# A change to a kernel

A Trainium2 kernel in Tile for eight cores. Each change is traced through the code before it is run; then its result is given, and at the end why.

## The inputs

From the reference program:

~~~python
D_MODEL = 1024
BATCH = 1
SEQ = 512
DEPTH = 2
N_HEADS = 8
N_KV_HEADS = 2
HEAD_DIM = 64
ATTN_WIDTH = N_HEADS * HEAD_DIM
KV_WIDTH = N_KV_HEADS * HEAD_DIM
WINDOW = 128
BLOCK = 128
ROPE_DIM = HEAD_DIM // 4
ROPE_THETA = 500000.0
CONV_WIDTH = D_MODEL - ATTN_WIDTH
CONV_K = 3
MIX_WIDTH = ATTN_WIDTH + CONV_WIDTH
IN_WIDTH = ATTN_WIDTH + 2 * KV_WIDTH + 3 * CONV_WIDTH
SPLITS = (ATTN_WIDTH, ATTN_WIDTH + KV_WIDTH, ATTN_WIDTH + 2 * KV_WIDTH,
          ATTN_WIDTH + 2 * KV_WIDTH + CONV_WIDTH, ATTN_WIDTH + 2 * KV_WIDTH + 2 * CONV_WIDTH)
N_EXPERT_GROUPS = 4
EXPERTS_PER_GROUP = 8
N_EXPERTS = N_EXPERT_GROUPS * EXPERTS_PER_GROUP
TOP_K = 2
D_EXPERT = 512
MOE_BLOCK = 256
EPS = 1e-6
NEG_INF = -1e30
kernel_name = "hymba_style_hybrid_encoder"
_drawn_inputs = setup_float32
def setup_float32(seed: int = 0) -> dict:
    key = jax.random.key(0)
    ks = jax.random.split(key, 17)
    f32 = jnp.float32
    nrm = lambda k, shape, scale: jax.random.normal(k, shape, f32) * scale
    res_scale = (2.0 * DEPTH) ** -0.5
    return {
        "x": nrm(ks[0], (BATCH, SEQ, D_MODEL), 1.0),
        "norm_mix": 1.0 + nrm(ks[1], (DEPTH, D_MODEL), 0.02),
        "w_in": nrm(ks[2], (DEPTH, D_MODEL, IN_WIDTH), D_MODEL ** -0.5),
        "attn_sink": nrm(ks[3], (DEPTH, N_HEADS), 0.5),
        "conv_w": nrm(ks[4], (DEPTH, CONV_K, CONV_WIDTH), CONV_K ** -0.5),
        "norm_attn_out": 1.0 + nrm(ks[5], (DEPTH, ATTN_WIDTH), 0.02),
        "norm_conv_out": 1.0 + nrm(ks[6], (DEPTH, CONV_WIDTH), 0.02),
        "w_out": nrm(ks[7], (DEPTH, MIX_WIDTH, D_MODEL), MIX_WIDTH ** -0.5 * res_scale),
        "norm_ffn": 1.0 + nrm(ks[8], (DEPTH, D_MODEL), 0.02),
        "w_router_group": nrm(ks[9], (DEPTH, D_MODEL, N_EXPERT_GROUPS), D_MODEL ** -0.5),
        "b_router_group": nrm(ks[10], (DEPTH, N_EXPERT_GROUPS), 0.01),
        "w_router_expert": nrm(ks[11], (DEPTH, D_MODEL, N_EXPERTS), D_MODEL ** -0.5),
        "b_router_expert": nrm(ks[12], (DEPTH, N_EXPERTS), 0.01),
        "w_expert_gate": nrm(ks[13], (DEPTH, N_EXPERTS, D_MODEL, D_EXPERT), D_MODEL ** -0.5),
        "w_expert_up": nrm(ks[14], (DEPTH, N_EXPERTS, D_MODEL, D_EXPERT), D_MODEL ** -0.5),
        "w_expert_down": nrm(ks[15], (DEPTH, N_EXPERTS, D_EXPERT, D_MODEL), D_EXPERT ** -0.5 * res_scale),
        "norm_final": 1.0 + nrm(ks[16], (D_MODEL,), 0.02),
    }
def setup_float32(seed=0):
    import zlib
    import numpy as np
    out = dict(_drawn_inputs(seed))
    spreads = {}
    factors = {'attn_sink': 8.0,
     'norm_attn_out': 3.4,
     'norm_conv_out': 3.776,
     'norm_ffn': 2.805,
     'b_router_group': 5.68,
     'b_router_expert': 5.755,
     'norm_final': 2.864}
    for name, (base, spread) in spreads.items():
        noise = np.random.default_rng([zlib.crc32(name.encode()), seed]).standard_normal(out[name].shape)
        drawn = base * np.exp(spread * noise) if base else spread * noise
        out[name] = __import__('jax').numpy.asarray(drawn.astype(out[name].dtype))
    for name, factor in factors.items():
        out[name] = (out[name] * factor).astype(out[name].dtype)
    return out
def setup_inputs():
    return {k: jnp.asarray(v).astype(jnp.bfloat16) for k, v in setup_float32(0).items()}
~~~

## The kernel

This version passes the check below. Parts that the changes do not touch are left out, as marked.

~~~python
import ml_dtypes
import numpy as np
import concourse.bass as bass
from concourse import mybir
F32 = mybir.dt.float32
BF = mybir.dt.bfloat16
U32 = mybir.dt.uint32
I32 = mybir.dt.int32
PAIR = 127
ALU = mybir.AluOpType
ACTF = mybir.ActivationFunctionType
AX = mybir.AxisListType
L = 2
# ... lines 14 to 16 left out
GROUPS = [list(range(8))]
MS = {mybir.EngineType.PE, mybir.EngineType.Activation, mybir.EngineType.DVE, mybir.EngineType.Pool}
# ... lines 19 to 27 left out
def _consts():
# ... lines 29 to 53 left out
    mprev = np.where(m >= k, np.float32(0), neg)
    mnext = np.where(m <= k, np.float32(0), neg)
# ... lines 56 to 66 left out
    slots = np.broadcast_to(np.arange(1, 257, dtype=np.float32)[None, :], (128, 256))
# ... lines 68 to 73 left out
def kernel(tc, ins, outs):
    nc = tc.nc
    out = outs[0]
    V, S, G, PE = nc.vector, nc.scalar, nc.gpsimd, nc.tensor
# ... lines 78 to 82 left out
    with es:
        const = es.enter_context(tc.tile_pool(name="const", bufs=1))
        wp = es.enter_context(tc.tile_pool(name="wp", bufs=1))
        ep = es.enter_context(tc.tile_pool(name="ep", bufs=4))
        big = es.enter_context(tc.tile_pool(name="big", bufs=1))
        wk = es.enter_context(tc.tile_pool(name="wk", bufs=1))
        sm = es.enter_context(tc.tile_pool(name="sm", bufs=1))
        ps1 = es.enter_context(tc.tile_pool(name="ps1", bufs=1, space=bass.MemoryType.PSUM))
        ps2 = es.enter_context(tc.tile_pool(name="ps2", bufs=1, space=bass.MemoryType.PSUM))
# ... lines 92 to 108 left out
        def Bk(i, shape, dt=F32):
            t = banks[i][:] if i < 4 else pairs[(i - 4) // 2][:, (i % 2) * 512:(i % 2) * 512 + 512]
            if dt != F32:
                t = t.bitcast(dt)
            return shaped(t[0:shape[0], 0:int(np.prod(shape[1:]))], shape)
# ... lines 114 to 124 left out
        xr = big.tile([128, 512], BF, name="xr", tag="xr", bufs=1)
# ... lines 126 to 133 left out
        def fill(n):
            for _ in range(n):
                PE.matmul(banks[3][:, 384:512], zw[:], zw[:], start=True, stop=True)
        def warm(bank, n):
            for _ in range(n):
                PE.matmul(Bk(bank, [128, 4, 128]), zw[:], zw[:].unsqueeze(1).broadcast_to([128, 4, 128]), start=True, stop=True)
        wa = wp.tile([128, 8, 384], BF, name="wa")
# ... lines 141 to 144 left out
        with tc.manual_schedule(engines={mybir.EngineType.Activation, mybir.EngineType.SP, mybir.EngineType.Pool}):
# ... lines 146 to 171 left out
        eyeF, pairF, blkF = cf[:, 1024:1152], cf[:, 1152:1280], cf[:, 1280:1284]
# ... lines 173 to 175 left out
        eyeB, mprev, mnext, onesB = (cb[:, i * 128:(i + 1) * 128] for i in range(4))
        slots, upperB, startB = cb[:, 512:768], cb[:, 768:896], cb[0:2, 896:912]
        onesF = const.tile([128, 128], F32, name="onesF")
        V.memset(onesF[:], 1.0)
        def load_gvec(ap1d, nm, eng=S):
            t = wk.tile([128, 512], BF, name=nm, tag="gv", bufs=1)
            for h in range(2):
                eng.dma_start(out=t[h * 64:(h + 1) * 64, :],
                            in_=ap1d[h * 512:(h + 1) * 512].partition_broadcast(64))
            return t
        def rstd_of(ssq_ap, n, k):
            ms = sm.tile([128, k], F32, name="ms", tag=f"ms{k}")
            V.tensor_scalar(ms[:], ssq_ap, 1.0 / n, 1e-6, ALU.mult, ALU.add)
            rs = sm.tile([128, k], F32, name="rs", tag=f"rs{k}")
            G.tensor_tensor(rs[:], ms[:], nhalf[:, 0:k], ALU.pow)
            return rs
        def row_norm(x_t, g_t, out_dt=F32):
            junk = wk.tile([128, 512], F32, name="junk", tag="t2", bufs=10)
            ssp = sm.tile([128, 1], F32, name="ssp")
            S.activation(junk[:], x_t[:], ACTF.Square, accum_out=ssp[:])
            ps = P1([128, 1])
            PE.matmul(ps[:], pairF, ssp[:], start=True, stop=True)
            rs = rstd_of(ps[:], 1024.0, 1)
            hh = wk.tile([128, 512], out_dt, name="hh", tag="t2", bufs=10)
            V.scalar_tensor_tensor(hh[:], x_t[:], rs[:], g_t[:], ALU.mult, ALU.mult)
            return hh
        def load_wa(l, gate):
            nonlocal wa
            wa = wp.tile([128, 8, 384], BF, name="wa")
            V.tensor_copy(wa[0:1, 0, 0:2], gate)
# ... lines 206 to 209 left out
        late = [(xr[h * 64:(h + 1) * 64, :], ins["x"][0, bass.ds(pid * 64, 64), h * 512:(h + 1) * 512]) for h in range(2)]
        for l in range(L):
            late += [
                (wr2[:, l, :, 0:4], ins["w_router_group"][l].rearrange("(k p) n -> p k n", p=128)),
                (wr2[:, l, :, 8:40], ins["w_router_expert"][l].rearrange("(k p) n -> p k n", p=128)),
                (biasB[:, l, 0:4], ins["b_router_group"][l].partition_broadcast(64)),
                (biasB[:, l, 8:40], ins["b_router_expert"][l].partition_broadcast(64)),
# ... lines 217 to 219 left out
        rsB = wk.tile([128, 512], F32, name="rsB", tag="t2", bufs=10)
        for l in range(L):
            ycol = sb[:, l, 0:1]
            sneg = snegs[:, l:l + 1]
            wr = wr2[:, l]
            bias = biasB[:, l]
# ... lines 226 to 233 stand in the diff
                return wo
            wts = wts_next if l > 0 else {}
            def load_experts(specs, gate=None, wts=wts, l=l, geng=V):
                for nm, kk, src, ids in specs:
                    for i in ids:
                        t = ep.tile([128, kk, 4096 // kk], BF, name=nm)
                        if gate is not None:
                            geng.tensor_copy(t[0:1, 0, 0:2], gate)
                            gate = None
                        nc.sync.dma_start(out=t[:], in_=ins[src][l, bass.ds(pid + 8 * i, 1)].rearrange("o (k p) n -> p (o k) n", p=128))
                        wts[nm, i] = t
            if l == 0:
                GU = (("wg", 8, "w_expert_gate", range(4)), ("wu", 8, "w_expert_up", range(1)))
                WD = (("wu", 8, "w_expert_up", range(1, 4)),)
            else:
                GU = (("wg", 8, "w_expert_gate", range(2)), ("wu", 8, "w_expert_up", range(3, 4)),
                      ("wg", 8, "w_expert_gate", range(2, 3)))
                WD = (("wg", 8, "w_expert_gate", range(3, 4)), ("wd", 4, "w_expert_down", range(2)))
            WD2 = (("wd", 4, "w_expert_down", range(4) if l == 0 else range(2, 4)),)
            if l == 0:
                with tc.manual_schedule(engines={mybir.EngineType.SP}):
                    wo = load_wo()
                    for o, i in late:
                        nc.sync.dma_start(out=o, in_=i)
                    gff = load_gvec(ins["norm_ffn"][0], "gff", nc.sync)
                    load_experts(GU)
# ... lines 260 to 266 left out
                with tc.manual_schedule(engines=MS):
                    def xsq(tt, eng):
                        junk = wk.tile([128, 1024], BF, name="junk", tag="t2", bufs=10)
                        if eng is S:
                            S.activation(junk[:], xt[:, tt, :], ACTF.Square, accum_out=ssx[:, tt:tt + 1])
                        else:
                            eng.scalar_tensor_tensor(junk[:], xt[:, tt, :], 1.0, xt[:, tt, :], ALU.mult, ALU.mult,
                                                     accum_out=ssx[:, tt:tt + 1])
# ... lines 275 to 319 left out
            def proj(m, out, lo=0, hi=16):
                o = out if l == 0 else out.rearrange("p (r t) -> p r t", r=8)
                for n in range(lo, hi):
                    k, hl = n % 8, n // 8
                    ms = slice(m * 128, (m + 1) * 128)
                    if l == 0:
                        PE.matmul(o, waL[:, k, ms] if hl else waH[m][:, k, :], xT[:, k, :], start=(n == 0), stop=(n == 15))
                    else:
                        half, kk = n // 8, n % 4
# ... lines 329 to 331 left out
            if l > 0:
                rsB = wk.tile([128, 512], F32, name="rsB", tag="t2", bufs=10)
            ms = tc.manual_schedule(engines=MS)
            ms.__enter__()
            prs = Bk(3, [128, 512])
            if l == 0:
# ... lines 338 to 341 left out
                for k in range(8):
                    if k == 4:
                        S.copy(rsB[:], prs[:])
                    whi(1, k)
                wlo(1, range(6))
            else:
                warm(1, 4)
                proj(0, pj[0], 0, 4)
                pn = Bk(3, [64, 1])
                for half in range(2):
                    PE.matmul(pn[:], sqs[:, half], onesF[:, 0:1], start=(half == 0), stop=(half == 1))
                proj(0, pj[0], 4, 8)
                rsn = sm.tile([64, 3], F32, name="rsn")
                V.tensor_scalar(rsn[:, 0:1], pn[:], 1.0 / 1024, 1e-6, ALU.mult, ALU.add)
                G.tensor_tensor(rsn[:, 1:2], rsn[:, 0:1], nhalf[0:64, 0:1], ALU.pow)
                rsm = sm.tile([64, 2], BF, name="rsm")
                G.tensor_copy(rsm[:, 0:1], rsn[:, 1:2])
                G.tensor_tensor(rsm[:, 1:2], rsn[:, 1:2], rsm[:, 0:1], ALU.subtract)
                cc.remote_dma_broadcast_einops(rsr[:], rsm[:], remote_sem=cc.sems[4], repeat="R p f -> S p R f")
                ms.__exit__(None, None, None)
                cc.wait_inc(cc.sems[4], 16, acquire=[rsr[:]])
                ccr.__exit__(None, None, None)
                yx = big.tile([128, 4096], BF, name="yx", tag="ex", bufs=2)
                yT = yx[:, 0:1024].rearrange("p (r l t) -> p r l t", r=8, l=2)
                sr = yx[:, 1024:1056].bitcast(F32).rearrange("p (r t) -> p r t", r=8)
                ycc = tc.collective(replica_groups=GROUPS, shared_outs=[yT, sr], sems=2)
                cc = ycc.__enter__()
# ... lines 369 to 374 stand in the diff
                proj(2, pj[2], 2, 4)
                for r in range(8):
                    for hl in range(2):
# ... lines 378 to 390 stand in the diff
            if l == 0:
                proj(1, pj[1], 0, 8)
            else:
                proj(1, pj[1], 8, 10)
            PE.matmul(prot[:], permF, qk[:], start=True, stop=True)
# ... lines 396 to 403 stand in the diff
            if l == 0:
                wlo(2, range(3))
# ... lines 406 to 424 stand in the diff
            V.tensor_tensor(qkl[:], qk[:], qkh[:], ALU.subtract)
            V.tensor_copy(kh[:, 1, :], qkl[64:128, :])
            if l == 0:
                wlo(2, range(5, 8))
            vh = wk.tile([128, 2, 4, 64], BF, name="vh", tag="t2", bufs=10)
            geo = []
            for n in range(4):
                k0, k1 = max(0, n - 1), min(3, n + 1)
                geo.append((k0, k1 - k0 + 1))
            pss = {}
            def att_score(n):
                k0, nk = geo[n]
                W = nk * 128
                qs = slice(n * 128, (n + 1) * 128)
# ... lines 439 to 453 stand in the diff
            yp = wk.tile([128, 8, 2, 64], BF, name="yp", tag="t2", bufs=10)
            pr4 = wk.tile([128, 4, 400], F32, name="pr4", tag="hg", bufs=1)
            pth2 = wk.tile([128, 2, 2, 3, 128], BF, name="pth2", tag="hid")
            pys = [Bk(2 * (n % 2), [64, 512]) for n in range(4)]
            pq = Bk(1, [128, 4, 2])
            sqp = sm.tile([128, 16], F32, name="sqp")
            mxs = sm.tile([128, 4, 4], F32, name="mxs")
            pts, ptp = {}, {}
            def red(n):
                V.tensor_reduce(mxs[:, n, 0:1], pss[n], AX.X, ALU.min)
            def ex(n):
                W = geo[n][1] * 128
                S.activation(pr4[:, n, 0:W + 1], pss[n], ACTF.Exp, bias=mxs[:, n, 0:1], scale=-1.0, accum_out=mxs[:, n, 1:2])
            def rc(n):
                V.reciprocal(mxs[:, n, 2:3], mxs[:, n, 1:2])
                pts[n] = wk.tile([128, 2, 384], BF, name="pb", tag="t2", bufs=10)
            def phi(n):
                W = geo[n][1] * 128
                S.activation(pts[n][:, 0, 0:W], pr4[:, n, 0:W], ACTF.Copy, scale=mxs[:, n, 2:3])
            def plo(n):
                W = geo[n][1] * 128
                V.scalar_tensor_tensor(pts[n][:, 1, 0:W], pr4[:, n, 0:W], mxs[:, n, 2:3], pts[n][:, 0, 0:W],
                                       ALU.mult, ALU.subtract)
            def pturn(n):
                nk = geo[n][1]
                ptp[n] = pt = Bk((3, 1, 4, 6)[n], [128, 2, nk, 128], BF)
# ... lines 480 to 484 left out
            def att_out(n):
                k0, nk = geo[n]
                qs = slice(n * 128, (n + 1) * 128)
# ... lines 488 to 493 left out
            def yhi(n):
                qs = slice(n * 128, (n + 1) * 128)
                pyn = pys[n][:, qs].rearrange("p (s t) -> p s t", s=2)
                S.activation(yp[0:64, 2 * n:2 * n + 2, 0, :], pyn, ACTF.Copy, scale=ycol[0:64])
            def ysq(n):
                qs = slice(n * 128, (n + 1) * 128)
                S.activation(sq[0:64, qs], pys[n][:, qs], ACTF.Square)
            def ylo(n):
                qs = slice(n * 128, (n + 1) * 128)
# ... lines 503 to 520 left out
            if l == 0:
# ... lines 522 to 524 left out
                ycc = tc.collective(replica_groups=GROUPS, shared_outs=[yT, sr], sems=2)
                cc = ycc.__enter__()
                r1, r2 = cc.sems
# ... lines 528 to 533 left out
            ex(1)
            V.tensor_tensor(vh[:, 1], psv[:], vh[:, 0], ALU.subtract)
            plo(0)
            rc(1)
            S.copy(uS[64:128, :], pj[2][0:64, :])
            G.tensor_tensor(uS[64:128, :], uS[64:128, :], rs2[64:128, :], ALU.mult)
# ... lines 540 to 545 left out
            ex(2)
            evt(0, V)
            rc(2)
# ... lines 549 to 551 left out
            pturn(1)
            S.activation(cv[64:128, :], z[64:128, 0:512], ACTF.Copy, scale=sb[64:128, l, 1:2])
            ex(3)
            evt(1, V)
            att_out(0)
            plo(2)
# ... lines 558 to 564 stand in the diff
            yhi(0)
            V.scalar_tensor_tensor(cv[64:128, :], z[64:128, 2:514], sb[64:128, l, 3:4], cv[64:128, :], ALU.mult, ALU.add)
            G.tensor_tensor(cv[64:128, :], vb[64:128, :], cv[64:128, :], ALU.mult)
            evt(2, V)
            pturn(3)
            fill(10)
# ... lines 571 to 578 left out
            fill(12)
            yhi(2)
            ylo(2)
            S.activation(yp[64:128, :, 0, :], cvr, ACTF.Copy, scale=ycol[64:128])
            V.scalar_tensor_tensor(yp[64:128, :, 1, :], cvr, ycol[64:128], yp[64:128, :, 0, :], ALU.mult, ALU.subtract)
            yhi(3)
            ylo(3)
            cc.remote_dma_broadcast_einops(yT.rearrange("p r l t -> p r (l t)"), yp[:].rearrange("p s l t -> p (s l t)"),
                                           remote_sem=r1, rearrange="R p (S f) -> S p R f")
# ... lines 588 to 593 stand in the diff
                warm(3, 6)
            for h in range(2):
                for a in range(2):
                    V.tensor_copy(sqp[h * 64:(h + 1) * 64, :].rearrange("p (n a i) -> p n a i", n=4, a=2)[:, :, a, :],
                                  pq[a * 64:(a + 1) * 64])
            cc.remote_dma_broadcast_einops(sr, sqp[:], remote_sem=r2, rearrange="R p (S f) -> S p R f")
            ms.__exit__(None, None, None)
            cc.wait_inc(r1, 16, acquire=[yT])
            cc.wait_inc(r2, 16, acquire=[sr])
            ycc.__exit__(None, None, None)
            hs = big.tile([128, 4, 2, 2, 512], BF, name="hs", tag="ex", bufs=2)
            gtm = sm.tile([128, 4, 4], F32, name="gtm")
            HL = 2 if l == 0 else 1
            hcc = tc.collective(replica_groups=GROUPS, shared_outs=[hs[:, :, 0:HL], gtm[:]], sems=4)
            cc = hcc.__enter__()
            rg, rh0, rh1, rl = cc.sems
            def send_hs(hl, sem, hs_):
                for h in hs_:
                    cc.remote_dma_broadcast_einops(hs[:, :, hl, h, :], hp[h * 64:(h + 1) * 64, hl, :],
                                                   remote_sem=sem, repeat="R (a b) f -> S (R a) b f", sizes={"b": 4})
            load_experts(WD, yT[0:1, 7, 0, 0:2])
            ms = tc.manual_schedule(engines=MS)
            ms.__enter__()
            srd = sm.tile([128, 2], F32, name="srd")
            x1 = big.tile([128, 512], F32, name="x1", tag="x1")
            x1g = wk.tile([128, 512], F32, name="x1g", tag="t2", bufs=10)
            junk = wk.tile([128, 512], F32, name="junk", tag="t2", bufs=10)
            xg = wk.tile([128, 4, 2, 64], F32, name="xg", tag="t2", bufs=10)
            hr = wk.tile([128, 2, 4, 128], BF, name="hr", tag="t2", bufs=10)
            hp = wk.tile([128, 2, 512], BF, name="hp", tag="t2", bufs=10)
            ssp = sm.tile([128, 2], F32, name="ssp")
            plg = Bk(3, [64, 40])
            pss2 = Bk(0, [128, 1])
            pst2 = [Bk(1 + f, [128, 2, 2, 64]) for f in range(2)]
            gT = gcol[:, 16 + 8 * l:24 + 8 * l].rearrange("p (h j) -> p j h", h=2)
            def oproj(f, lo, hi):
                pA, pC = Bk(4 + 2 * f, [128, 256]), Bk(5 + 2 * f, [128, 256])
                for R in range(lo, hi):
# ... lines 632 to 637 left out
            def x1_half(f):
                cs = slice(f * 256, (f + 1) * 256)
# ... lines 640 to 706 left out
            cc.remote_dma_broadcast_einops(gtm[:], gdp[:], remote_sem=rg,
# ... lines 708 to 715 left out
            cc.wait_inc(rg, 16, acquire=[gtm[:]])
            cc.wait_inc(rh0, 16, acquire=[hs[:, :, 0, 0]])
            cc.wait_inc(rh1, 16, acquire=[hs[:, :, 0, 1]])
            if HL == 2:
                cc.wait_inc(rl, 32, acquire=[hs[:, :, 1]])
            hcc.__exit__(None, None, None)
            ms = tc.manual_schedule(engines=MS | {mybir.EngineType.SP})
# ... lines 723 to 735 left out
                slot = sm.tile([128, 4], F32, name="slot", bufs=2)
# ... lines 737 to 750 left out
            wg, wu, wd = ([wts[nm, i] for i in range(4)] for nm in ("wg", "wu", "wd"))
# ... lines 752 to 848 left out
            QS = (0, 2, 1, 3) if l == 0 else (0, 2, 1, 3)
# ... lines 850 to 864 left out
            def down_evac(dc, tag="t2", bank=None):
                pd = Bk(dc % 2 if bank is None else bank, [128, 2, 256])
                yT = wk.tile([128, 256], F32, name="yTs", tag=tag, bufs=10 if tag == "t2" else 3)
                if HL == 1:
                    S.copy(yT[:], pd[:, 0, :])
                else:
                    S.copy(yT[:], pd[:, 1, :])
                    V.tensor_tensor(yT[:], pd[:, 0, :], yT[:], ALU.add)
                return yT
            def down_turn(dc, yT):
                pt = Bk(DB[QS.index(dc // 2)][0], [128, 2, 2, 128])
                for st in range(2):
                    PE.transpose(pt[:, st, dc % 2, :], yT[:, st * 128:(st + 1) * 128], eyeF)
            def down_scale(q, ys):
                pt = Bk(DB[QS.index(q)][0], [128, 2, 256])
                qs = slice(q * 256, (q + 1) * 256)
                S.copy(ys[:, :, 0, qs], pt[:])
                if HL == 2:
                    V.tensor_tensor(ys[:, :, 1, qs], pt[:], ys[:, :, 0, qs], ALU.subtract)
            def down_quarter(q, hid, ys, dyn):
                yTs = []
                for dc in (2 * q, 2 * q + 1):
                    down_mm(dc, hid, dyn)
                    yTs.append(down_evac(dc, "t1"))
                for c in range(2):
# ... lines 890 to 896 stand in the diff
                    n = 0
                    for st in range(2):
                        for hl in range(HL):
                            PE.matmul(pcs[j // 2][:, j % 2, :], selT[:, st, j, :], ys[:, st, hl, q * 256:(q + 1) * 256],
                                      start=(n == 0), stop=(not extra and n == 2 * HL - 1))
                            n += 1
                    if extra:
                        for hl in range(HL):
# ... lines 905 to 911 stand in the diff
                                                                   min_val=1, max_val=256)
                PE.move_shape([PE.shape_register(i) for i in range(4)],
# ... lines 914 to 926 stand in the diff
                        mr = sm.tile([128, 4, 4], F32, name="mr")
                        V.scalar_tensor_tensor(mr[:], cur[:], 64.0, mkB[:], ALU.is_le, ALU.mult)
                        V.scalar_tensor_tensor(mr[:], cur[:], 1.0, mr[:], ALU.is_ge, ALU.mult)
                        ps2 = sm.tile([128, 4, 4], F32, name="ps2")
                        V.tensor_tensor(ps2[:], cur[:], sgnB, ALU.mult)
                        V.tensor_tensor(ps2[:], ps2[:], baseB, ALU.add)
                        V.tensor_tensor(ps2[:], ps2[:], mr[:], ALU.mult)
                        sel2 = choose(ps2[:], "t2")
                        selT2 = wk.tile([128, 2, 4, 128], BF, name="selT", tag="t2", bufs=10)
                        experts_hidden(hg2, hid2, sel2, selT2, False, gsB2)
                        for q in range(4):
                            down_quarter(q, hid2, ys2, False)
                            pc2 = combine_quarter(q, selT2, ys2)
                            for j in range(4):
                                acc = wk.tile([128, 256], F32, name="acc", tag="t1", bufs=3)
                                V.tensor_tensor(acc[:], pc2[j // 2][:, j % 2, :], px[:, j, q, 0, :], ALU.add)
                                if HL == 2:
                                    V.tensor_tensor(acc[:], acc[:], px[:, j, q, 1, :], ALU.add)
                                V.tensor_copy(px[:, j, q, 0, :], acc[:])
                                if HL == 2:
# ... lines 947 to 954 stand in the diff
            selT = wk.tile([128, 2, 4, 128], BF, name="selT", tag="t2", bufs=10)
# ... lines 956 to 980 stand in the diff
                    down_part(i, hid, (c,))
                def E(i, c):
                    tiles[2 * QS[i] + c] = down_evac(2 * QS[i] + c, bank=DB[i][c])
                def TS(i):
# ... lines 985 to 991 stand in the diff
                    (S.copy if HL == 2 or a == 0 else V.tensor_copy)(part[:, js, q, 0, :], pc[a])
                    if HL == 2:
                        V.tensor_tensor(part[:, js, q, 1, :], pc[a], part[:, js, q, 0, :], ALU.subtract)
                    if a == 1:
                        h, half = q // 2, q % 2
                        cc.remote_dma_broadcast_einops(rc[h * 64:(h + 1) * 64, :, half, :],
                                                       part[:, :, q].rearrange("p b l f -> p b (l f)"),
                                                       remote_sem=cc.sems[half], rearrange="R (S a) b f -> S (a b) R f")
                def SC(i):
                    down_scale(QS[i], ys)
# ... lines 1002 to 1028 left out
                TS(3)
                SC(3)
                send(1, 1)
                C(2)
                send(2, 0)
                send(2, 1)
                C(3)
# ... lines 1036 to 1041 stand in the diff
                x2T = big.tile([128, 4, 2, 64], F32, name="x2T", tag="x1")
                pay = wk.tile([128, 2, 2, 2, 2, 64], BF, name="pay", tag="t2", bufs=10)
                sq2 = wk.tile([128, 4, 2, 64], F32, name="sq2", tag="t2", bufs=10)
                sqs = wk.tile([128, 2, 64], F32, name="sqs", tag="t1", bufs=3)
                pn = Bk(3, [64, 1])
                xq = wk.tile([128, 4, 2, 64], F32, name="xq", tag="t2", bufs=10)
                gN = gcol[:, 8 * l + 8:8 * l + 16].rearrange("p (h j) -> p j h", h=2)
                for half in range(2):
                    cc.wait_inc(cc.sems[half], 32, acquire=[rc[:, :, half, :]])
                    ms = tc.manual_schedule(engines=MS)
                    ms.__enter__()
                    js = slice(2 * half, 2 * half + 2)
                    px2 = [Bk(4 + 2 * half + h, [128, 2, 64]) for h in range(2)]
                    for c in range(2):
                        n = 0
                        for R in range(8):
                            for hl in range(HL):
                                for h in range(2):
                                    hp_ = slice(h * 64, (h + 1) * 64)
                                    PE.matmul(px2[h][:, c, :], rc[hp_, R, half, hl * 256 + c * 128:hl * 256 + (c + 1) * 128],
                                              eyeB[hp_, hp_], start=(n == 0), stop=(n == 8 * HL - 1))
                                n += 1
                    if half == 0:
                        warm(1, 5)
                    px2a = Bk2(half, [128, 2, 512])[:, :, 0:128].rearrange("p h (c t) -> p c h t", c=2)
                    V.tensor_tensor(x2T[:, js], px2a, x1T[:, js], ALU.add)
                    V.tensor_tensor(xq[:, js], x2T[:, js], gN[:, js].unsqueeze(3).broadcast_to([128, 2, 2, 64]), ALU.mult)
                    S.copy(pay[:, half, 0], xq[:, js])
                    V.tensor_tensor(pay[:, half, 1], xq[:, js], pay[:, half, 0], ALU.subtract)
                    cc.remote_dma_broadcast_einops(hT_next[half][:].rearrange("p r l k t -> p r (l k t)"),
                                                   pay[:, half].rearrange("p l j h t -> p (l j h t)"), remote_sem=cc.sems[2 + half],
                                                   repeat="R p f -> S p R f")
                    S.activation(sq2[:, js], x2T[:, js], ACTF.Square)
                    V.tensor_reduce(sqs[:, half], sq2[:, js].rearrange("p j h t -> p t (j h)"), AX.X, ALU.add)
# ... lines 1076 to 1125 stand in the diff
~~~

## The check

Each version is built for the chip and then run in the instruction-level simulator with its race detector on. The run must end, and the outputs must be finite and agree with the reference within bounds. A version can fail by a data race, a semaphore race, a deadlock, NaN or inf, wrong values, a read of memory that it has not written, or a refusal by the build. The simulator fills memory that was never written with NaN and refuses most reads of bytes that still belong to an earlier tile. Tile gives a tile its slot at its first write; tiles of one tag take their slots in the order in which the code first writes them, while other ready work may be reordered; a deadlock over slots is found when the kernel is built. The race detector takes semaphore waits and drains, with what follows from them, as order. Queue order serves between TensorE's matmuls and transposes, except in the row-tile case below; on another engine it does not order a compute instruction's write after an earlier compute instruction's read, whatever the distance. It also counts as data races, when nothing orders them, two engines on one PSUM bank and 32-partition quadrant, reads included; two matmuls from different row tiles of one tiling mode into one bank and quadrant; and two Pool instructions in which different Q7 cores both read or both write the same 16 partitions, the cores being counted from each operand's start partition. A wait on an engine's compute instruction covers its earlier compute instructions. Most reads of SBUF or PSUM bytes last written under another tensor's name are refused, padding included.

## Change 1, to the kernel above

~~~diff
--- before.py
+++ after.py
@@ -226,8 +226,8 @@
             def load_wo():
                 wo = wp.tile([128, 8, 1024], BF, name="wo")
                 if l > 0:
-                    V.tensor_copy(wo[0:1, 0, 0:2], rsB[0:1, 0:2])
-                    V.tensor_copy(wo[64:65, 0, 0:2], rsB[64:65, 0:2])
+                    V.tensor_copy(wo[0:1, 0, 0:2], rsr[0:1, 7, :])
+                    V.tensor_copy(wo[64:65, 0, 0:2], rsr[0:1, 7, :])
                 for h in range(2):
                     nc.sync.dma_start(out=wo[h * 64:(h + 1) * 64, :, :],
                                       in_=ins["w_out"][l, h * 512:(h + 1) * 512, :].rearrange("(r p) n -> p r n", p=64))
@@ -369,6 +369,8 @@
                 r1, r2 = cc.sems
                 ms = tc.manual_schedule(engines=MS)
                 ms.__enter__()
+                wo = load_wo()
+                load_experts(GU, rsr[0:1, 7, :])
                 proj(1, pj[1], 0, 8)
                 proj(2, pj[2], 0, 2)
                 proj(0, pj[0], 8, 16)
@@ -378,13 +380,10 @@
                         PE.matmul(prs[:, r * 64:(r + 1) * 64], rsr[:, r, hl:hl + 1].broadcast_to([64, 128]), eyeB[0:64, 0:64],
                                   start=(hl == 0), stop=(hl == 1))
                 S.copy(rsB[:], prs[:])
-                wo = load_wo()
                 proj(2, pj[2], 4, 8)
             rs2 = wk.tile([128, 512], F32, name="rs2", tag="t2", bufs=10)
             qk = wk.tile([128, 512], F32, name="qk", tag="t2", bufs=10)
             V.tensor_tensor(qk[:], pj[0][:], rsB[:], ALU.mult)
-            if l > 0:
-                load_experts(GU, rsB[0:1, 0:2])
             if l == 0:
                 wlo(1, range(6, 8))
             prot = Bk(3, [128, 512])
@@ -396,8 +395,8 @@
             rot = wk.tile([128, 512], F32, name="rot", tag="t2", bufs=10)
             qc = wk.tile([128, 512], F32, name="qc", tag="t2", bufs=10)
             G.tensor_tensor(qc[:], qk[:], cosT, ALU.mult)
-            G.tensor_tensor(rs2[64:128, :], rsB[64:128, :], rsB[64:128, :], ALU.mult)
-            if l == 0:
+            if l == 0:
+                G.tensor_tensor(rs2[64:128, :], rsB[64:128, :], rsB[64:128, :], ALU.mult)
                 G.tensor_copy(sb[:, :, 0:1], sb16[:, :, 0:1])
                 G.tensor_copy(sb[64:128, :, 1:4], sb16[64:128, :, 1:4])
             V.tensor_tensor(rot[:], prot[:], sinT, ALU.mult)
@@ -406,19 +405,15 @@
                 proj(1, pj[1], 8, 16)
             else:
                 proj(1, pj[1], 10, 16)
-                pxr = Bk(7, [128, 4, 128])
-                for j in range(4):
-                    PE.transpose(pxr[:, j, :], x2T[:, j].rearrange("p h t -> p (h t)"), eyeF)
             qkh = wk.tile([128, 512], BF, name="qkh", tag="t2", bufs=10)
             qkl = wk.tile([128, 512], BF, name="qkl", tag="t2", bufs=10)
             kh = wk.tile([64, 2, 512], BF, name="kh", tag="t2", bufs=10)
             vb = wk.tile([128, 512], F32, name="vb", tag="t2", bufs=10)
             V.tensor_tensor(qkh[:], qc[:], rot[:], ALU.add)
             G.tensor_tensor(qk[:], qc[:], rot[:], ALU.add)
+            if l > 0:
+                G.tensor_tensor(rs2[64:128, :], rsB[64:128, :], rsB[64:128, :], ALU.mult)
             S.copy(kh[:, 0, :], qkh[64:128, :])
-            if l > 0:
-                xr = big.tile([128, 512], F32, name="xr", tag="xr", bufs=1)
-                S.copy(xr[:], pxr[:].rearrange("p j f -> p (j f)"))
             if l == 0:
                 wlo(2, range(3, 5))
             V.tensor_tensor(vb[:], pj[1][:], rsB[:], ALU.mult)
@@ -439,15 +434,15 @@
                 ks = slice(k0 * 128, k0 * 128 + W)
                 ps = Bk((4, 6, 5, 7)[n], [128, W + 1])
                 PE.matmul(ps[:, 0:W], qkh[0:64, qs], kh[:, 0, ks], start=True, stop=False)
-                PE.matmul(ps[:, 0:W], qkl[0:64, qs], kh[:, 0, ks], start=False, stop=False)
-                PE.matmul(ps[:, 0:W], qkh[0:64, qs], kh[:, 1, ks], start=False, stop=False)
-                mm = []
+                rest = [(ps[:, 0:W], qkl[0:64, qs], kh[:, 0, ks]), (ps[:, 0:W], qkh[0:64, qs], kh[:, 1, ks])]
+                mask = []
                 if n > 0:
-                    mm.append((0, mprev))
+                    mask.append((ps[:, 0:128], eyeB, mprev))
                 if n < 3:
-                    mm.append((nk - 1, mnext))
-                for i, (kb, mt) in enumerate(mm):
-                    PE.matmul(ps[:, kb * 128:(kb + 1) * 128], eyeB, mt, start=False, stop=(i == len(mm) - 1))
+                    mask.append((ps[:, W - 128:W], eyeB, mnext))
+                rest = rest + mask if l == 0 else mask + rest
+                for i, (o, a, b) in enumerate(rest):
+                    PE.matmul(o, a, b, start=False, stop=(i == len(rest) - 1))
                 PE.matmul(ps[:, W:W + 1], onesB[0:1, :], sneg, start=True, stop=True)
                 pss[n] = ps
             sq = wk.tile([128, 512], F32, name="sq", tag="t2", bufs=10)
@@ -558,7 +553,12 @@
             rc(3)
             phi(3)
             V.scalar_tensor_tensor(cv[64:128, :], z[64:128, 1:513], sb[64:128, l, 2:3], cv[64:128, :], ALU.mult, ALU.add)
-            fill(10)
+            if l == 0:
+                fill(10)
+            else:
+                pxr = Bk(5, [128, 4, 128])
+                for j in range(4):
+                    PE.transpose(pxr[:, j, :], x2T[:, j].rearrange("p h t -> p (h t)"), eyeF)
             pturn(2)
             att_out(1)
             plo(3)
@@ -588,6 +588,9 @@
             ysq(2)
             S.activation(sq[64:128, :], cv[64:128, :], ACTF.Square)
             ysq(3)
+            if l > 0:
+                xr = big.tile([128, 512], F32, name="xr", tag="xr", bufs=1)
+                S.copy(xr[:], pxr[:].rearrange("p j f -> p (j f)"))
             for n in range(4):
                 att_sum(n)
             if l > 0:
@@ -890,7 +893,7 @@
                     down_turn(2 * q + c, yTs[c])
                 down_scale(q, ys)
             def combine_quarter(q, selT, ys, extra=False):
-                cb_ = ((4, 6), (4, 6), (4, 0), (6, 2))[QS.index(q)] if extra else (4, 6)
+                cb_ = ((4, 6), (4, 6), (4, 0), (6, 2))[QS.index(q)]
                 pcs = [Bk(b, [128, 2, 256]) for b in cb_]
                 ov = PE.shape_register(4)
                 for j in range(4):
@@ -905,7 +908,8 @@
                             PE.matmul(pcs[j // 2][:, j % 2, :].shape_from_register(ov), eyeB, px[:, j, q, hl, :].shape_from_register(ov),
                                       start=False, stop=(hl == HL - 1))
                 return pcs
-            px = wp.tile([128, 4, 4, HL, 256], BF, name="px", tag="wo")
+            pxw = wp.tile([128, 8192], BF, name="px", tag="wo")
+            px = pxw[:, 0:4096 * HL].rearrange("p (j q l f) -> p j q l f", j=4, q=4, l=HL)
             G.memset(px[:, :, :, :, 0:1], 0.0)
             def set_shapes():
                 _, nreg = nc.values_load_multi_w_load_instructions(cni[0:1, 0:5], engines=[mybir.EngineType.PE],
@@ -914,13 +918,18 @@
                               [[(-1 if i % 2 else 1, nreg[i]), (256, HL)] for i in range(4)])
                 PE.move_shape([PE.shape_register(4)], [[(1, nreg[4])]])
             def overflow():
-                with tc.If(trips > 0, preferred_fallthrough_block=False):
-                    V.memset(px[:], 0.0)
-                    room = big.tile([128, 2, 4096], BF, name="room", tag="ex", bufs=2)
+                if True:
+                    V.memset(px, 0.0)
+                    if l == 0:
+                        room2 = big.tile([128, 2, 4096], BF, name="room", tag="ex", bufs=2)
+                        room = [room2[:, 0], room2[:, 1]]
+                    else:
+                        room1 = wp.tile([128, 8, 384], BF, name="wa")
+                        room = [room1[:].rearrange("p k n -> p (k n)"), pxw[:, 4096:8192]]
                     hg2 = wk.tile([128, 8, 2, 256], BF, name="hg", tag="hg", bufs=1)
-                    hid2 = room[:, 0, 0:2048].rearrange("p (k l s) -> p k l s", k=4, l=2)
-                    gsB2 = room[:, 0, 2048:2560].bitcast(F32)
-                    ys2 = room[:, 1].rearrange("p (a l d) -> p a l d", a=2, l=2)
+                    hid2 = room[0][:, 0:2048].rearrange("p (k l s) -> p k l s", k=4, l=2)
+                    gsB2 = room[0][:, 2048:2560].bitcast(F32)
+                    ys2 = room[1].rearrange("p (a l d) -> p a l d", a=2, l=2)
                     cur = sm.tile([128, 4, 4], F32, name="cur")
                     V.tensor_tensor(cur[:], offB, pcs[:], ALU.add)
                     with tc.For_i(0, trips):
@@ -947,8 +956,6 @@
                                     V.tensor_tensor(px[:, j, q, 1, :], acc[:], px[:, j, q, 0, :], ALU.subtract)
                         V.tensor_scalar(cur[:], cur[:], -64.0, None, ALU.add)
                     V.memset(selT[:], 0.0)
-                    if l > 0:
-                        fill(50)
             hg = wk.tile([128, 8, 2, 256], BF, name="hg", tag="hg", bufs=1)
             hid = wk.tile([128, 4, 2, 256], BF, name="hid", tag="hid")
             gsB = wk.tile([128, 256], F32, name="gsB", tag="gsB", bufs=1)
@@ -956,25 +963,30 @@
             experts_hidden(hg, hid, sel, selT, True, gsB[:])
             trips = nc.values_load(cni[0:1, 5:6], min_val=0, max_val=8)
             ms.__exit__(None, None, None)
-            overflow()
-            ys = wk.tile([128, 2, 2, 1024], BF, name="ys", tag="hg", bufs=1)
-            part = big.tile([128, 4, 4, HL, 256], BF, name="part", tag="ex", bufs=2)
-            rc = big.tile([128, 8, 2, HL * 256], BF, name="rc", tag="ex", bufs=2)
+            if l == 0:
+                with tc.If(trips > 0, preferred_fallthrough_block=False):
+                    overflow()
+                part = big.tile([128, 4, 4, HL, 256], BF, name="part", tag="ex", bufs=2)[:]
+                rc = big.tile([128, 8, 2, HL * 256], BF, name="rc", tag="ex", bufs=2)[:]
+            else:
+                rp = big.tile([128, 2, 4096], BF, name="rp", tag="ex", bufs=2)
+                rc = rp[:, 0].rearrange("p (r h f) -> p r h f", r=8, h=2)
+                part = rp[:, 1].rearrange("p (b q l f) -> p b q l f", b=4, q=4, l=1)
             if l + 1 < L:
                 hT_next = [ep.tile([128, 8, 2, 4, 64], BF, name="hT", tag="wg") for _ in range(2)]
                 rsr = sm.tile([64, 8, 2], BF, name="rsr")
-                shared = [rc[:], hT_next[0][:], hT_next[1][:], rsr[:]]
+                shared = [rc, hT_next[0][:], hT_next[1][:], rsr[:]]
             else:
-                fin = [ep.tile([128, 8, 256], BF, name="fin", tag="wg") for _ in range(2)]
+                fin = ep.tile([128, 8, 512], BF, name="fin", tag="wg")
                 fr = sm.tile([128, 8, 1], F32, name="fr")
-                shared = [rc[:], fin[0][:], fin[1][:], fr[:]]
-            ccr = tc.collective(replica_groups=GROUPS, shared_outs=shared, sems=len(shared) + 1)
+                shared = [rc, fin[:], fr[:]]
+            ccr = tc.collective(replica_groups=GROUPS, shared_outs=shared, sems=5)
             cc = ccr.__enter__()
-            if True:
+            def down_phase(extra, cc):
+                ys = wk.tile([128, 2, 2, 1024], BF, name="ys", tag="hg", bufs=1)
                 ms = tc.manual_schedule(engines=MS)
                 ms.__enter__()
                 if l + 1 < L:
-                    wts_next = {}
                     load_experts((("wu", 8, "w_expert_up", range(3)),), zw[0:1, 0:2], wts_next, l + 1, G)
                 tiles, pcq = {}, {}
                 def D(i, c):
@@ -985,7 +997,7 @@
                     for dc in (2 * QS[i], 2 * QS[i] + 1):
                         down_turn(dc, tiles[dc])
                 def C(i):
-                    pcq[i] = combine_quarter(QS[i], selT, ys, True)
+                    pcq[i] = combine_quarter(QS[i], selT, ys, extra)
                 def send(i, a):
                     q, pc = QS[i], pcq[i]
                     js = slice(2 * a, 2 * a + 2)
@@ -1036,6 +1048,61 @@
                 send(3, 0)
                 send(3, 1)
                 ms.__exit__(None, None, None)
+            def finale(cc):
+                gfin = load_gvec(ins["norm_final"], "gfin", nc.sync)
+                xn = big.tile([128, 512], F32, name="xr", tag="xr", bufs=1)
+                ho = wk.tile([128, 2, 256], BF, name="ho", tag="t2", bufs=10)
+                junk = wk.tile([128, 512], F32, name="junk", tag="t2", bufs=10)
+                ssp = sm.tile([128, 2], F32, name="ssp")
+                pss = Bk(2, [128, 1])
+                for half in range(2):
+                    cc.wait_inc(cc.sems[half], 32, acquire=[rc[:, :, half, :]])
+                    ms = tc.manual_schedule(engines=MS)
+                    ms.__enter__()
+                    cs = slice(half * 256, (half + 1) * 256)
+                    pxs = Bk(half, [128, 256])
+                    for R in range(8):
+                        PE.matmul(pxs[:], eyeB, rc[:, R, half, :], start=(R == 0), stop=(R == 7))
+                    if half == 0:
+                        warm(3, 4)
+                    V.tensor_tensor(xn[:, cs], pxs[:], x1[:, cs], ALU.add)
+                    S.activation(junk[:, cs], xn[:, cs], ACTF.Square, accum_out=ssp[:, half:half + 1])
+                    V.tensor_tensor(ho[:, half], xn[:, cs], gfin[:, cs], ALU.mult)
+                    PE.matmul(pss, pairF, ssp[:, half:half + 1], start=(half == 0), stop=(half == 1))
+                    cc.remote_dma_broadcast_einops(fin[:, :, cs], ho[:, half], remote_sem=cc.sems[2 + half], repeat="R p f -> S p R f")
+                    ms.__exit__(None, None, None)
+                ms = tc.manual_schedule(engines=MS)
+                ms.__enter__()
+                rs = rstd_of(pss, 1024.0, 1)
+                cc.remote_dma_broadcast_einops(fr[:], rs[:], remote_sem=cc.sems[4], repeat="R p f -> S p R f")
+                ms.__exit__(None, None, None)
+                fo = [ep.tile([128, 4, 512], BF, name="fo", tag="wu") for _ in range(2)]
+                cc.wait_inc(cc.sems[2], 16, acquire=[fin[:, :, 0:256]])
+                cc.wait_inc(cc.sems[3], 16, acquire=[fin[:, :, 256:512]])
+                cc.wait_inc(cc.sems[4], 16, acquire=[fr[:]])
+                with tc.manual_schedule(engines=MS | {mybir.EngineType.SP}):
+                    for g in range(2):
+                        for i in range(4):
+                            q = 4 * g + i
+                            if i == 3:
+                                S.activation(fo[g][:, i], fin[:, q], ACTF.Copy, scale=fr[:, q, :])
+                            else:
+                                V.tensor_scalar(fo[g][:, i], fin[:, q], fr[:, q, :], None, ALU.mult)
+                        for h in range(2):
+                            nc.sync.dma_start(
+                                out=out[0, g * 256:(g + 1) * 256, h * 512:(h + 1) * 512].rearrange("(r t) f -> t r f", r=4),
+                                in_=fo[g][h * 64:(h + 1) * 64])
+            if l + 1 < L:
+                wts_next = {}
+                down_phase(True, cc)
+            else:
+                with tc.If(trips > 0, preferred_fallthrough_block=False) as arm:
+                    overflow()
+                    down_phase(True, cc)
+                    finale(cc)
+                with arm.Else():
+                    down_phase(False, cc)
+                    finale(cc)
             if l == 0:
                 gff = load_gvec(ins["norm_ffn"][1], "gff", nc.sync)
             if l + 1 < L:
@@ -1076,50 +1143,4 @@
                     ms.__exit__(None, None, None)
                 for half in range(2):
                     cc.wait_inc(cc.sems[2 + half], 16, acquire=[hT_next[half][:]])
-            else:
-                gfin = load_gvec(ins["norm_final"], "gfin", nc.sync)
-                xn = big.tile([128, 512], F32, name="xr", tag="xr", bufs=1)
-                ho = wk.tile([128, 2, 256], BF, name="ho", tag="t2", bufs=10)
-                junk = wk.tile([128, 512], F32, name="junk", tag="t2", bufs=10)
-                ssp = sm.tile([128, 2], F32, name="ssp")
-                pss = Bk(2, [128, 1])
-                for half in range(2):
-                    cc.wait_inc(cc.sems[half], 32, acquire=[rc[:, :, half, :]])
-                    ms = tc.manual_schedule(engines=MS)
-                    ms.__enter__()
-                    cs = slice(half * 256, (half + 1) * 256)
-                    pxs = Bk(half, [128, 256])
-                    for R in range(8):
-                        PE.matmul(pxs[:], eyeB, rc[:, R, half, :], start=(R == 0), stop=(R == 7))
-                    if half == 0:
-                        warm(3, 4)
-                    V.tensor_tensor(xn[:, cs], pxs[:], x1[:, cs], ALU.add)
-                    S.activation(junk[:, cs], xn[:, cs], ACTF.Square, accum_out=ssp[:, half:half + 1])
-                    V.tensor_tensor(ho[:, half], xn[:, cs], gfin[:, cs], ALU.mult)
-                    PE.matmul(pss, pairF, ssp[:, half:half + 1], start=(half == 0), stop=(half == 1))
-                    cc.remote_dma_broadcast_einops(fin[half][:], ho[:, half], remote_sem=cc.sems[2 + half], repeat="R p f -> S p R f")
-                    ms.__exit__(None, None, None)
-                ms = tc.manual_schedule(engines=MS)
-                ms.__enter__()
-                rs = rstd_of(pss, 1024.0, 1)
-                cc.remote_dma_broadcast_einops(fr[:], rs[:], remote_sem=cc.sems[4], repeat="R p f -> S p R f")
-                ms.__exit__(None, None, None)
-        fo = ep.tile([128, 8, 512], BF, name="fo", tag="wu")
-        cc.wait_inc(cc.sems[2], 16, acquire=[fin[0][:]])
-        cc.wait_inc(cc.sems[3], 16, acquire=[fin[1][:]])
-        cc.wait_inc(cc.sems[4], 16, acquire=[fr[:]])
-        with tc.manual_schedule(engines=MS | {mybir.EngineType.SP}):
-            for r in range(4):
-                for q in (2 * r, 2 * r + 1):
-                    for half in range(2):
-                        o = fo[:, q, half * 256:(half + 1) * 256]
-                        if half == 0:
-                            S.activation(o, fin[half][:, q], ACTF.Copy, scale=fr[:, q, :])
-                        else:
-                            V.tensor_scalar(o, fin[half][:, q], fr[:, q, :], None, ALU.mult)
-                if r % 2 == 1:
-                    for h in range(2):
-                        (nc.sync if h == 0 else S).dma_start(
-                            out=out[0, (r - 1) * 128:(r + 1) * 128, h * 512:(h + 1) * 512].rearrange("(r t) f -> t r f", r=4),
-                            in_=fo[h * 64:(h + 1) * 64, 2 * r - 2:2 * r + 2, :])
         ccr.__exit__(None, None, None)
~~~

### Trace

1. Hunks in diff order.
- `load_wo`: at l=1 the gate copies read `rsr[0:1, 7, :]`; tag `wo`.
- `wo` and `load_experts(GU, ...)` move up, to just after `ycc` is entered; tags `wo`, `wg`, `wu`.
- `rs2` square on G moves later for l=1; tag `t2`.
- `pxr` moves from bank 7 to bank 5 and later in the code; `xr` follows it.
- `att_score`: mask matmuls come second at l=1.
- `fill(10)` becomes the four transposes at l=1.
- `combine_quarter`: banks by `QS.index(q)` in every call.
- `px` becomes a view of `pxw`, [128, 8192], tag `wo`.
- `overflow`: loses its own `If`; at l=1 `room` is made of a `wa` tile and the upper half of `pxw`.
- `part` and `rc` at l=1 are halves of one `rp`, tag `ex`; `fin` is one tile, tag `wg`; `ccr` is entered before the l=1 overflow.
- `down_phase` and `finale` become functions, called in both arms of an `If` at l=1; `fo` is two tiles, tag `wu`.

2. Gate copies. `rsr` is [64, 8, 2] BF, so `rsr[0:1, 7, :]` is two BF elements on partition 0, matching `wo[0:1, 0, 0:2]` and `t[0:1, 0, 0:2]`. The copy into `wo[64:65, ...]` has one SBUF input, so the Trainium skill's rule on two inputs in different quadrants does not bite. The bytes arrive before `cc.wait_inc(cc.sems[4], 16, acquire=[rsr[:]])`, which stands above. Closed.

3. Does the earlier `load_experts(GU, ...)` jam a queue? The code writes the SP loads at l=1 in the order `wo`, wg0, wg1, wu3, wg2. `ep` has `bufs=4`. The two `hT` tiles hold two `wg` slots, wg0 and wg1 take the other two, and wg2 needs an `hT` slot freed. That needs the `proj` matmuls on PE. Only the first tile, wg0, has a V copy; wg2 waits on SP alone. `proj` needs `wa` and `hT`, neither loaded behind wg2. V is not blocked behind wg2. Closed.

4. `rs2` at l=1 is first written after `qk`'s second write. Its readers stand later (`G.tensor_tensor(uS[64:128, :], ...)`). Its `t2` slot is taken later than before, so no point in the sequence gains a live `t2` tile. Closed.

5. Mask order. For n=0, W=256: start over 0:256, then mnext into `ps[:, 128:256]`, then two full products. For n=1, W=384: mprev into 0:128, mnext into 256:384. For n=3, W=256: mprev into 0:128 only. The first matmul sets the written bits of all W columns, so every later one adds. The columns equal the old `kb*128` slices. `ps[:, W:W+1]` starts after the group closes. Closed.

6. `pxr` in bank 5. Bank 5 held `pss[2]`, from `(4, 6, 5, 7)[n]`; its last read is `ex(2)`, printed before the transposes. Printed writers up to `S.copy(xr[:], ...)` use `pturn(2)` bank 4, `pturn(3)` bank 6, `pys` banks 0 and 2 and `fill` bank 3. Lines 571 to 578 are left out. `x2T` shares tag `x1` with l=1's `x1`, created later. `oproj` takes bank 5 afterwards. Nothing printed destroys the transposes early.

7. Combine banks. The overflow loop runs q=0,1,2,3 with QS=(0,2,1,3): banks (4,6), (4,0), (4,6), (6,2). For q=1, j=2,3 land in bank 0 and V reads them into `acc`; `down_quarter(2)` writes bank 0 next, and Tile orders same-bank access within one tensor. Each j's group is complete before the next `start` in that bank. With `extra=False`, `stop` falls at n == 2*HL-1, the last of the 2*HL matmuls. Closed.

8. `room` at l=1. `wa` gives 8*384 = 3072 BF; `hid2` takes 0:2048 and `gsB2` 2048:2560, which fits. `px` takes 4096*1 elements of `pxw`, and `ys2` takes 4096:8192 as 2*2*1024 = 4096. No overlap. The `wa` weights were read by `proj`, long before. Closed.

9. Tag `ex` at l=1, `bufs=2`. `yx`, then `hs`, then `rp`. `hs` remains live through a possible overflow, and `rp` takes the slot of `yx`, whose printed uses are earlier. Moving `room` out of `ex` is what lets `hs` and `rp` hold both slots through the overflow. `rc` is 8*2*256 = 4096 and `part` 4*4*1*256 = 4096; both fit a half. Closed.

10. Tag `wg` at l=1, `bufs=4`. Question: which slot does `fin` get? The l=1 tiles are wg0, wg1 and wg2 from `GU` and wg3 from `WD`. After the `hT` tiles go, the four slots hold exactly wg0 to wg3. Formerly `overflow()` stood before `fin`. Now `shared = [rc, fin[:], fr[:]]` and `ccr.__enter__()` come first, and `overflow()` runs inside the later `If`.

11. Does overflow use `wg`? It calls `experts_hidden(hg2, hid2, sel2, selT2, False, gsB2)`, which rebuilds the hidden activations for the remaining tokens of this core's four experts. The body is left out, but the gate weights are the `wg` list bound above it, and a hidden layer needs all four. So a release of any of wg0 to wg3 stands behind the `If`.

12. Does the entry claim `fin`? Peers write it remotely in either arm, and cores may take different arms, since `trips` comes from each core's own `cni`. One address common to all cores, free before any peer sends, has to be settled at the entry, and `shared_outs` names it there. Then the entry waits for a `wg` slot, the slot waits for the `If`, and the `If` contains sends and waits under `cc`, so it follows the entry. That is a cycle, present on every schedule and independent of `trips`. The entry's code is not printed.

13. `fo` under tag `wu` is first written in `finale`, after overflow inside each arm, so the same trap does not catch it. At l=0 the `hT` tiles, also tag `wg`, are created after the closed `If`. `fin` is exposed.

14. Arms. Both run `down_phase` then `finale`, with the same sends on `cc.sems[0]` to `cc.sems[4]` and the same waits of 32 and 16, so cores in different arms still match. `sems=5` equals the old `len(shared) + 1` = 5. `fo[g][:, i]` holds q=4g+i and stores to rows g*256 + i*64. Closed.

15. Weighing. Arithmetic, banks and sends hold. The one fault found is `fin` needing a `wg` slot before the overflow that still reads all four `wg` tiles. Forecast: the build finds a slot deadlock, subject to the entry claiming its shared outputs.

Verdict before the run: it deadlocks (chance of passing: 36 in 100).

### Result

The version deadlocked.

~~~text
concourse.bass_interp.DeadlockException: Deadlock detected!
Tile fin_3597 (needed by I-3599, InstRemoteDMABroadcastHostgenTriggerAnt from kernel.py::984) is waiting for a slot of tag 'wg' of pool 'ep' (bufs=4); all of that tag's slots are held by wg_2624, wg_2627, wg_2631, wg_2900.
If the tiles on a line above must be live at the same time, raise bufs= for their tag or give some of them another tag.
Core 0, ins I-3601, BassTileConditionalBlock from kernel.py::1099 deadlocked waiting for instruction I-3599, InstRemoteDMABroadcastHostgenTriggerAnt from kernel.py::984 to complete in instruction I-3601
Core 0, ins I-4801, BassTilePoolBoundary (release boundary of pool ps2) from kernel.py::83 deadlocked waiting for instruction I-3641, InstMatmult from kernel.py::801 to complete in instruction I-4801
Core 0, ins I-4801, BassTilePoolBoundary (release boundary of pool ps2) from kernel.py::83 deadlocked waiting for instruction I-4195, InstMatmult from kernel.py::903 to complete in instruction I-4801
Core 0, ins I-4801, BassTilePoolBoundary (release boundary of pool ps2) from kernel.py::83 deadlocked waiting for instruction I-3868, InstMatmult from kernel.py::810 to complete in instruction I-4801
Core 0, ins I-4801, BassTilePoolBoundary (release boundary of pool ps2) from kernel.py::83 deadlocked waiting for instruction I-3768, InstMatmult from kernel.py::810 to complete in instruction I-4801
Core 0, ins I-4801, BassTilePoolBoundary (release boundary of pool ps2) from kernel.py::83 deadlocked waiting for instruction I-4322, InstMatmult from kernel.py::903 to complete in instruction I-4801
Core 0, ins I-4801, BassTilePoolBoundary (release boundary of pool ps2) from kernel.py::83 deadlocked waiting for instruction I-3668, InstMatmult from kernel.py::801 to complete in instruction I-4801
[cut]
~~~

## Trying a fix

Steps 10 to 12: `fin_3597`, needed by trigger I-3599, waits for one of four `wg` slots, all held until conditional I-3601, itself waiting for I-3599. `fin` needs bytes free throughout overflow; at l=1 half of `hs` is unused. Nested `fo`, behind four `wu` tiles, likely repeats it.

~~~diff
--- before.py
+++ after.py
@@ -605,7 +605,8 @@
             cc.wait_inc(r2, 16, acquire=[sr])
             ycc.__exit__(None, None, None)
-            hs = big.tile([128, 4, 2, 2, 512], BF, name="hs", tag="ex", bufs=2)
             gtm = sm.tile([128, 4, 4], F32, name="gtm")
             HL = 2 if l == 0 else 1
+            hsw = big.tile([128, 8192], BF, name="hs", tag="ex", bufs=2)
+            hs = hsw[:, 0:4096 * HL].rearrange("p (b l h f) -> p b l h f", b=4, l=HL, h=2)
             hcc = tc.collective(replica_groups=GROUPS, shared_outs=[hs[:, :, 0:HL], gtm[:]], sems=4)
             cc = hcc.__enter__()
@@ -978,5 +979,5 @@
                 shared = [rc, hT_next[0][:], hT_next[1][:], rsr[:]]
             else:
-                fin = ep.tile([128, 8, 512], BF, name="fin", tag="wg")
+                fin = hsw[:, 4096:8192].rearrange("p (r f) -> p r f", r=8)
                 fr = sm.tile([128, 8, 1], F32, name="fr")
                 shared = [rc, fin[:], fr[:]]
@@ -1077,5 +1078,5 @@
                 cc.remote_dma_broadcast_einops(fr[:], rs[:], remote_sem=cc.sems[4], repeat="R p f -> S p R f")
                 ms.__exit__(None, None, None)
-                fo = [ep.tile([128, 4, 512], BF, name="fo", tag="wu") for _ in range(2)]
+                fo = [pxw[:, 4096 + g * 2048:6144 + g * 2048].rearrange("p (r f) -> p r f", r=4) for g in range(2)]
                 cc.wait_inc(cc.sems[2], 16, acquire=[fin[:, :, 0:256]])
                 cc.wait_inc(cc.sems[3], 16, acquire=[fin[:, :, 256:512]])
~~~

Neither `fin` nor `fo` needs a new slot. `fin` takes 8*512 = 4096 elements beside the 4096 of l=1's `hs`; `fo` takes 2*2048 in the upper half of `pxw`, after the last use of `ys2`. Space does not grow. The risks are left-out code that relies on the shape of `hs`, the entry's claim being tracked by whole tile, and a fault in the new arms that the early deadlock hid. Chance of passing: 60 in 100.

The patched version passed the check.

The run confirms that the entry no longer waits for a `wg` slot, though the patched version was not run on a chip. The patch cures the fault for the check: `fin` lies beside l=1's half of `hs`, and the code adds no wait for it. Apart from where `fin` and `fo` are placed, every part of the change stays. Moving `fo` rested on a guess that the left-out body of `experts_hidden` reads the `wu` tiles; no run tested that hunk alone, so its need is not proven.

## Why change 1 failed

The rule is that a tile needs a slot at its first write, which the entry counts as for a shared output, and that a slot is freed only after the last use of the tile that holds it. The first half comes from the check's text and the message; the second is inferred from the holders that the message lists. Before the change, `overflow()` stood ahead of `fin` and of `ccr.__enter__()`, so the gate tiles could be released first. After it, their release stands behind the conditional, and the conditional waits for the entry.

On a chip. The build stops while the instructions are being ordered, so no program exists and nothing reaches a chip.

The trace in hindsight. The forecast was right. Step 12 decided it, and step 10 counted the holders that the message lists. One step is false in part: step 13 puts `fo` "after overflow inside each arm", but `overflow()` stands in the `If` arm alone, and the `Else` arm calls only `down_phase` and `finale`. Step 2 is loose in saying that the bytes arrive before `cc.wait_inc`: that call only declares the count and executes nothing, and it is the gate copies, as later reads of `rsr`, that wait for it. Step 11 rested on the left-out body of `experts_hidden`, and step 12 on the unprinted entry; the message settles that the entry's line claims `fin`. Step 13's "the same trap does not catch it" about `fo` is a guess: the `wu` tiles are likely read in the overflow too, the message does not reach them, and the patched version moves `fo` out of `wu`, so its pass does not settle the point. Step 12's remark that a claim inside an arm would end the cycle is a guess of the same kind: the `Else` arm has no `overflow()` to be past, and no run tested such a claim. Steps 3 and 6 also leaned on left-out lines. Of the lines of steps 5 to 9, the patched version changes only that of `hs`, whose tag stays `ex`, and passes.

To carry over. When code that uses tiles is moved after a collective's entry, check whether any tile in `shared_outs` needs a slot of a tag whose holders are all released only by that code. Count the holders against `bufs`.
